# A change to a kernel

A Trainium2 kernel in raw Bass. Each change is traced through the code before it is run; then its result is given, and at the end why.

## The inputs

From the reference program:

~~~python
D_MODEL = 1024
BATCH = 1
SEQ = 512
DEPTH = 2
GRID_W = 64
CTX_LEN = 256
GROUP_W = D_MODEL // 4
D_MIX = 4 * GROUP_W
NA_HEADS = 4
NA_HD = GROUP_W // NA_HEADS
NA_KH = 8
NA_KW = 16
MLA_HEADS = 4
MLA_NOPE = 64
MLA_ROPE = 32
MLA_V = GROUP_W // MLA_HEADS
MLA_Q_RANK = 256
MLA_KV_RANK = 128
DIFF_HEADS = 4
DIFF_V = GROUP_W // DIFF_HEADS
DIFF_QK = DIFF_V // 2
SSD_D_INNER = GROUP_W
SSD_HD = 64
SSD_HEADS = SSD_D_INNER // SSD_HD
SSD_GROUPS = 2
SSD_STATE = 128
SSD_CONV = 5
SSD_CHUNK = 64
SSD_XBC = SSD_D_INNER + 2 * SSD_GROUPS * SSD_STATE
NA_IN = 3 * NA_HEADS * NA_HD
MLA_IN = MLA_Q_RANK + MLA_KV_RANK + MLA_ROPE
DIFF_IN = 2 * DIFF_HEADS * 2 * DIFF_QK + DIFF_HEADS * DIFF_V
SSD_IN = SSD_D_INNER + SSD_XBC + 2 * SSD_HEADS
N_IN = NA_IN + MLA_IN + DIFF_IN + SSD_IN
SPLIT_AT = [NA_IN, NA_IN + MLA_IN, NA_IN + MLA_IN + DIFF_IN]
ROPE_DIM = 32
ROPE_BASE = 10000.0
Q_BLOCK = 128
MOE_GROUPS = 4
MOE_EPG = 4
MOE_EXPERTS = MOE_GROUPS * MOE_EPG
MOE_TOP_K = 2
~~~

The reference program's inputs, by name, type and shape:

~~~text
x: float32 [1, 512, 1024]
c: float32 [1, 1024]
ctx: float32 [1, 256, 1024]
c_ctx: float32 [1024]
w_mod: float32 [2, 1024, 6144]
b_mod: float32 [2, 6144]
g_mix: float32 [2, 1024]
w_in: float32 [2, 1024, 2984]
w_out: float32 [2, 1024, 1024]
na_g_q: float32 [2, 64]
na_g_k: float32 [2, 64]
na_rel_bias: float32 [2, 4, 15, 31]
mla_g_qa: float32 [2, 256]
mla_w_qb: float32 [2, 256, 384]
mla_g_kva: float32 [2, 128]
mla_w_kvb: float32 [2, 128, 512]
mla_g_q: float32 [2, 96]
mla_g_k: float32 [2, 96]
diff_g_q: float32 [2, 32]
diff_g_k: float32 [2, 32]
diff_lambda: float32 [2, 4, 32]
diff_g_sub: float32 [2, 64]
ssd_conv_w: float32 [2, 5, 768]
ssd_conv_b: float32 [2, 768]
ssd_dt_bias: float32 [2, 2, 4]
ssd_a_log: float32 [2, 2, 4]
ssd_d: float32 [2, 2, 4]
ssd_g_norm: float32 [2, 256]
g_ffn: float32 [2, 1024]
moe_w_group: float32 [2, 1024, 4]
moe_b_group: float32 [2, 4]
moe_w_expert: float32 [2, 1024, 16]
moe_b_expert: float32 [2, 16]
moe_w_gate: float32 [2, 16, 1024, 512]
moe_w_up: float32 [2, 16, 1024, 512]
moe_w_down: float32 [2, 16, 512, 1024]
~~~

## The kernel

This version passes the check below. Parts that the changes do not touch are left out, as marked.

~~~python
from contextlib import ExitStack
import math
import numpy as np
import concourse.bass as bass
from concourse import mybir
ALU = mybir.AluOpType
ACT = mybir.ActivationFunctionType
AX = mybir.AxisListType
F32 = mybir.dt.float32
I32 = mybir.dt.int32
P = 128
D = 1024
# ... lines 13 to 17 left out
NT = N // P
# ... lines 19 to 23 left out
HEADS = 4
HD = 64
# ... lines 26 to 37 left out
XM = XBC // P
NEAR = 2 * P
EXP, EPG, GROUPS, FF = 16, 4, 4, 512
FC = FF // P
TOPK = 2
C_ID, C_U, C_L, C_ONE = 0, 128, 256, 384
# ... lines 44 to 53 left out
C_KEY = C_CAP + LAYERS * 2 * EXP
C_SEL = C_KEY + EXP
C_START = C_SEL + 20
C_W = C_START + LAYERS * NBMAX
# ... lines 58 to 64 left out
def rank_items(L):
    r = [(pos, i, min(P, RANK_CAP[L][k] - i * P) // SUB) for pos, k in enumerate(ORDER) for i in range(-(-RANK_CAP[L][k] // P))]
    first = [next(n for n, it in enumerate(r) if it[0] == ORDER.index(k)) if k in ORDER else len(r) for k in range(EXP)]
# ... lines 68 to 80 left out
A_D = A_C + NT * PW
XW = N + 4
A_RAW = A_D + XM * XW
RAWW = XW + 4
A_E = A_RAW + 2 * RAWW
E_W = 8192
A_F = A_E + E_W
F_XB, F_KM, F_KN = 0, 3072, 6144
ARENA = A_F + 9216
M_X = 0
M_GU = [A_B + DC * N, A_B + DC * N + 2 * DC * FF, A_F - 1048]
# ... lines 92 to 99 left out
def constants():
    c = np.zeros((P, C_W), np.float32)
    i = np.arange(P)
    c[:, C_ID:C_ID + P] = np.eye(P)
# ... lines 104 to 117 left out
    c[:, C_SEL:C_SEL + 20] = np.arange(20)[None, :] == i[:, None] % 32
# ... lines 119 to 137 left out
def bc(ap, *free):
    return bass.AP(ap.tensor, ap.offset, [list(ap.ap[0])] + [list(x) for x in free])
# ... lines 140 to 146 left out
def build(nc, io, out):
    st = ExitStack()
    with st:
        sems = {}
        def S(name):
            if name not in sems:
                sems[name] = st.enter_context(nc.semaphore(name))
            return sems[name]
# ... lines 155 to 158 left out
        K = sb("consts", C_W)
# ... lines 160 to 176 left out
        PS = st.enter_context(nc.psum_tensor("ps", [P, 8, 512], F32))
# ... lines 178 to 182 left out
        def ar(off, n):
            return X[:, off:off + n]
# ... lines 185 to 188 left out
        xbcT = ar(A_D, XM * XW).rearrange("p (m n) -> p m n", m=XM)
# ... lines 190 to 192 left out
        kTm = ar(A_F, 4 * N).rearrange("p (h n) -> p h n", h=4)
        qTm = ar(A_F + 4 * N, 4 * N).rearrange("p (h n) -> p h n", h=4)
        kTn = ar(A_E, 4 * N).rearrange("p (h n) -> p h n", h=4)
        qTn = ar(A_E + 4096, 4 * N).rearrange("p (h n) -> p h n", h=4)
        prob_at = [A_F + 8 * N + q * N for q in range(4)] + [A_E + 4 * N, A_E + 4096 + 4 * N]
        gq = ar(A_D, NT * GQ_W).rearrange("p (t d) -> p t d", t=NT)
        xB = ar(A_F + F_XB, NT * 512).rearrange("p (t d) -> p t d", t=NT)
        ident = K[:, C_ID:C_ID + P]
        triU = K[:, C_U:C_U + P]
        triL = K[:, C_L:C_L + P]
        ones = K[:, C_ONE:C_ONE + P]
# ... lines 204 to 229 left out
        MOD_C, MOD_D, MOD_F = [A_C, A_C + 4096, A_C + 8192], A_D, A_F + 4096
        MOD_L = [M_GU[1], M_GU[1] + 4096, M_GU[2], M_GU[2] + 4096, M_D[0]]
        MOD_AT = (MOD_C + [MOD_D] + [MOD_F] + MOD_C + [MOD_F] + [A_C]
                  + [A_C, A_C + 4096, A_F + 4032, A_C + 8192, A_C, A_C + 8192, A_F + 4032] + [M_GU[1], M_GU[1] + 4096] + MOD_L)
# ... lines 234 to 324 left out
        def out_parts(u, o):
            g, h, t = ALLU[u]
            if g == "dif":
                return [(od[:, t + x, HD * h:HD * h + HD], o[:, x * HD:(x + 1) * HD], att_cols(2, u, 0)[:, x:x + 1])
# ... lines 329 to 363 left out
        SU = []
        for L in range(LAYERS):
            o0, o1 = [0, 1, 2, 3, 4, 5], [1, 0, 5, 4, 3, 2]
            SU += [(L, dd, o[i]) for i in range(NT) for dd, o in ((0, o0), (1, o1))]
        YU = [0]
        for L, dd, t in SU:
            YU.append(YU[-1] + (1 if t in out_tiles(L) else 0))
# ... lines 371 to 373 left out
        SUBS = [[(k, q) for k, it in enumerate(ITEMS[L]) for q in range(it[2])] for L in range(LAYERS)]
# ... lines 375 to 377 left out
            return G0[L] + sum(1 for k, _ in SUBS[L] if ITEMS[L][k][0] <= r)
        def first_sub(L, k):
            return SUBS[L].index((k, 0))
        TAIL_G = [n // SUB for n in TAIL_ROWS]
        TAIL_PE = [3 * n + 1 for n in TAIL_G]
        TAIL_DVE = [2 * TAIL_G[0] + 1, 3 * TAIL_G[1] + 1]
        TAIL_ACT = [2 * TAIL_G[0], TAIL_G[1]]
        TAIL_E, TAIL_I = [EXP - 1, 12], [NI[0], 12]
        def ring_e(L, pos):
            return pos + 1 if pos >= TAIL_E[L] else pos
        def ring_i(L, k):
            return k + 1 if k >= TAIL_I[L] else k
        def item_par(L, k):
            return ring_i(L, k) % 2
        def parity_items(L, k):
            return sum(1 for l2 in range(L + 1) for j in range(NI[l2]) if item_par(l2, j) == item_par(L, k) and (l2 < L or j < k))
        def stores(L, par, k):
            return 4 * sum(1 for l2 in range(L + 1) for j in range(NI[l2]) if item_par(l2, j) == par and (l2 < L or j < k))
        def slot_loads(n, L, pos):
            return sum(1 for l2 in range(L + 1) for j in range(EXP - 1)
                       if ring_e(l2, j) % n == ring_e(L, pos) % n and (l2 < L or j <= pos))
        def slot_before(n, L, pos):
            r = ring_e(L, pos) - n
            return None if r == TAIL_E[L] else r - 1 if r > TAIL_E[L] else r
        def tail_at(per, L, lo, i, n):
            return per[L] * i + per[0] * lo + n if L else per[0] * i + n
        def tail_mark(L, what, n):
            order = [("gu", 0), ("gu", 1), ("ht", 0)]
            order += [("gu", 2), ("ht", 1), ("dn", 0), ("ht", 2), ("dn", 1), ("dn", 2)] if TAIL_G[L] == 3 else [("dn", 0), ("ht", 1), ("dn", 1)]
            return 2 * (L + 1) + 2 + order.index((what, n))
        def next_item(L, g):
            k, q = SUBS[L][g]
            n = ITEMS[L][k][2]
            return k + 1 if q == max(n - 2, 0) and k + 1 < NI[L] else None
        OT0 = [0, NT]
        OTN = [NT, NT - CT]
        modrow_at = [(A_F + 8192, A_C + 12288), (A_F + 8128, A_F + 8640), (A_F + 8192, A_F + 8704)]
        silu_c = [ar(A_F + 8704, 32 * DC), ar(A_D + 4096, 32 * DC), ssd[:, 0:32 * DC]]
        def modrow(i):
            return ar(modrow_at[mod_part(i)][i % 2], 512)
        def mod_w(i):
            return ar(MOD_AT[i], 4096)
        rs = ar(A_F + 3264, N)
        wqb = ar(A_D, 768)
        wkvb = ar(A_D + XW, 512)
        sca = A_F + F_KM
        scs = A_F + F_KM + 3328
        nds = A_F + 8 * N
        def cT(t):
            return ar(scs + 384 * (t % 2), 384).rearrange("p (c n) -> p c n", c=3)
        def sq_m(t):
            return ar(scs + 768 + 768 * (t % 2), 768)
        def ncol(L, kind, n=P):
            return cols[0:n, COL_N + 4 * L + kind:COL_N + 4 * L + kind + 1]
        def att_cols(kind, u, k=0, n=4):
            a = 16 * kind + 4 * (u % 4) + (2 * k if ALLU[u][2] < CT else k)
            return att[:, a:a + n]
        def ratio_cols(u, n):
            return att[:, 48 + 2 * (u % 4):48 + 2 * (u % 4) + n]
        sq_dif = ar(A_D + 2048, NT * GW).rearrange("p (t d) -> p t d", t=NT)
        sq_scan = p[:, :, PSQ:PSQ + GW]
        near4 = ar(A_D, HEADS * 2 * NEAR).rearrange("p (h q n) -> p h q n", h=HEADS, q=2)
# ... lines 440 to 445 stand in the diff
            return ar(sca + 256 * (YU[w] % 2), 256)
        def Mall(w):
            return ar(sca + 512 + 512 * (YU[w] % 2), 512)
        def Mb(w, h):
            return Mall(w)[:, h * P:(h + 1) * P]
        def xdt(w):
            return ar(sca + 1536 + 256 * (w % 2), 256)
        def xdte(w):
            return ar(sca + 2048 + 256 * (w % 2), 256)
        def state(dd):
            return ar(sca + 2560 + 256 * dd, 256)
        ytmp = ar(sca + 3072, 256)
        yacc = ar(A_RAW, NT * GW).rearrange("p (t d) -> p t d", t=NT)
        ftok = ar(A_F, 2 * D).rearrange("p (b n) -> p b n", b=2)
        wr = ar(A_F + 2 * D + N, DC * 32).rearrange("p (k n) -> p k n", k=DC)
        RT = A_F + 4 * D
        def r_(off, n):
            return ar(RT + off, n)
        r_lg = r_(0, 120).rearrange("p (t n) -> p t n", t=NT)
        r_oh = [r_(420, 96).rearrange("p (t e) -> p t e", t=NT), r_(516, 96).rearrange("p (t e) -> p t e", t=NT)]
        r_pre = r_(852, (NT + 1) * EXP).rearrange("p (t e) -> p t e", t=NT + 1)
        lgT = ar(A_F + 2 * D, N)
        oh_row = ar(A_F + 6 * D, TOPK * NT * P).rearrange("p (k t n) -> p k t n", k=TOPK, t=NT)
        oh_blk = ar(A_F + 6 * D + TOPK * NT * P, TOPK * NT * NBMAX).rearrange("p (k t n) -> p k t n", k=TOPK, t=NT)
        r_sel = r_(612, 96).rearrange("p (t e) -> p t e", t=NT)
        def r6(k):
            return r_(168 + 6 * k, 6)
        def xg(par):
            return ar(M_X + par * D, D)
        def xT(par):
            return ar(M_X + 2 * D + par * D, D)
        def silu_g(g):
            return ar(M_X + 4 * D + (g % 2) * P, P)
        def hid_g(g):
            return ar(M_X + 4 * D + 2 * P + (g % 2) * P, P)
        def hidT_g(g):
            return ar(M_X + 4 * D + 4 * P + (g % 2) * P, P)
        def ysb(par):
            return ar(M_Y + par * D, D)
        def gu_w(r):
            return ar(M_GU[r % 3], 2 * DC * FF).rearrange("p (k n) -> p k n", k=DC)
        def gate_w(r):
            return gu_w(r)[:, :, 0:FF]
        def up_w(r):
            return gu_w(r)[:, :, FF:2 * FF]
        def down_w(r):
            return ar(M_D[r % 2], FC * D).rearrange("p (k n) -> p k n", k=FC)
        def gate_up_cols(r, c, q):
            return bc(ar(M_GU[r % 3] + 2 * c * FF + q * P, 1), (FF, 2), (1, P))
        def y_item(k):
            return dram["y_rows"][k * P:(k + 1) * P, :]
        def r12(i, k):
            return ar(M_GU[0] + (2 * (i % 4) + k) * D, D)
        def sq_tile(i):
            return ar(M_GU[1] + (i % 2) * D, D).rearrange("p (c n) -> p c n", c=DC)
        def w_diag(k, t):
            n = k * NT + t
            return rows[:, n * P:(n + 1) * P] if n < DC else ar(A_F + 7144 + (n - DC) * P, P)
        restok = ar(A_F, 4 * D).rearrange("p (b n) -> p b n", b=4)
        def residual(t):
            return hT[:, :, t * P:(t + 1) * P]
        gate_sub = ar(M_X + 4 * D + 14 * P, 2 * P)
# ... lines 508 to 524 left out
        def _(sp):
            sp.dma_start(K[:, :], io["consts"]).then_inc(S("tables_in"), 16)
# ... lines 527 to 560 left out
            for L in range(LAYERS):
# ... lines 562 to 597 left out
                sp.dma_start(ar(A_D, HEADS * 2 * NEAR), io["near"][L]).then_inc(S("bias_in"), 16)
# ... lines 599 to 688 left out
        def _(pe):
# ... lines 690 to 718 left out
            def token_roots():
# ... lines 720 to 722 left out
                for bk, (a, b) in enumerate(segs(0)):
                    last = pe.matmul(PS[:, 2 + bk, 0:b - a], ones, rs[:, a:b], start=True, stop=True)
                last.then_inc(S("rs_ps"), 1)
            def in_proj(L):
                k = 0
                for j, ch in enumerate(CH):
                    pe.wait_ge(S(f"win_in{j % 2}"), win_loads(L, j))
                    if ch[0] == "x":
                        for m in range(ch[1], ch[1] + ch[2]):
# ... lines 732 to 734 left out
                            for bk, (a, b) in enumerate(segs(0)):
# ... lines 736 to 776 left out
            def xb_transposes(L, half):
# ... lines 778 to 780 left out
                for t in range(3 * half, 3 * half + 3):
                    if t >= 2:
                        pe.wait_ge(S("xb_ev"), NT * L + t - 1)
                    for q in range(4):
                        last = pe.transpose(PS[:, 6 + t % 2, q * P:(q + 1) * P], xbcT[:, q, xcol(t):xcol(t) + P], ident)
# ... lines 786 to 828 left out
            def attention(L):
# ... lines 830 to 832 left out
                def operands(u, k):
# ... lines 834 to 836 left out
                    if g == "na":
                        return qTn[HD * k:HD * k + HD, h // 2], kTn[HD * k:HD * k + HD, h // 2]
# ... lines 839 to 852 left out
                def score(u, k, piece, last):
                    o, w, qh, kh = piece
                    ins = pe.matmul(PS[:, regions(u)[k] + o // 512, o % 512:o % 512 + w], qh, kh, start=True, stop=True,
                                    skip_group_check=True)
# ... lines 857 to 884 left out
                def keep_clock(b):
                    pe.matmul(PS[:, b, 320:512], ident, K[:, C_ID:C_ID + 192], start=True, stop=True, skip_group_check=True)
                def output(u):
                    g, h, t = ALLU[u]
                    b, o = 6 + O_SLOT[u] % 2, O_COL[u]
                    if (g == "dif" or g == "mla" and h == 0) and o:
                        keep_clock(b)
                    for q in range(len(fills(u))):
                        pe.wait_ge(S(f"at_ev{F_SLOT[u, q] % 2}"), F_SLOT[u, q] // 2 + 1)
                    if g == "na" and t == CT and h == 0:
                        pe.wait_ge(S("vn_in"), 64 * (L + 1))
                    if o == 0:
                        slot(O_SLOT[u])
                        if g == "dif" or g == "mla" and h == 0:
                            keep_clock(b)
                    nk = CT if t < CT else 4 if g == "na" else NT
                    if g == "dif":
                        for tt in range(CT if t < CT else 1):
                            for c in range(nk):
                                last = pe.matmul(PS[:, b, o + tt * HD:o + (tt + 1) * HD], probT(u, 0)[:, c, tt * P:(tt + 1) * P],
                                                 p[:, c, PDV + HD * h:PDV + HD * h + HD], start=(c == 0), stop=(c == nk - 1))
                    else:
                        w = P if t >= CT else 2 * P
                        for c in range(nk):
                            vc = c if c < CT or g == "mla" else CT + NEAR_CHUNKS[t - CT][c - CT]
                            for k in range(2):
                                v0 = (PM if g == "mla" else PNV) + HD * (h + k)
                                last = pe.matmul(PS[HD * k:HD * k + HD, b, o:o + w], p[:, vc, v0:v0 + HD], probT(u, k)[:, c, 0:w],
                                                 start=(c == 0), stop=(c == nk - 1), skip_group_check=True)
                    last.then_inc(S("at_ps"), 1)
                for i in range(n + 3):
                    u = u0 + i
                    nf = len(fills(u - 2)) if 0 <= i - 2 < n else 0
                    if long_unit(L, i):
                        if i == 1:
                            pe.wait_ge(S("pj_ev"), PJ0[L] + len(JOBS[L]))
                        scores_one(u, 0)
                        if i == 1:
                            for n_ in range(KTN[L][3], KTN[L][4]):
                                key_transposes(L, n_)
                            for par in range(2):
                                pe.wait_ge(S(f"kt_ev{par}"), kt_evs(L, 4, par))
                        for q in range((nf + 1) // 2):
                            fill(u - 2, q)
                        scores_one(u, 1)
                        for q in range((nf + 1) // 2, nf):
                            fill(u - 2, q)
                    else:
                        if i < n:
                            scores_pair(u)
                        for q in range(nf):
                            fill(u - 2, q)
                    if i >= 3:
                        output(u - 3)
                pe.wait_ge(S("mix_done"), L + 1)
                pe.wait_ge(S("exp_done"), 2 * (u0 + n))
                tl = out_tiles(L)
                for f, (half, i) in enumerate(FIN[L]):
                    for x in range(4):
                        t, c = tl[i + x // 2], x % 2
                        src = (yacc if half else od)[:, t, c * P:(c + 1) * P]
                        last = pe.transpose(PS[:, f, x * P:(x + 1) * P], src, ident)
                    last.then_inc(S("fin_ps"), 1)
            def scan_sums(L):
                pe.wait_ge(S("xb_ev"), NT * (L + 1))
                pe.wait_ge(S("la_done"), L + 1)
# ... lines 951 to 959 stand in the diff
                if i < n:
                    w = n * L + i
                    _, dd, t = SU[w]
                    if t in out_tiles(L):
# ... lines 964 to 976 stand in the diff
                    w = n * L + i - 1
                    _, dd, t = SU[w]
                    pe.wait_ge(S("xdt_done"), w + 1)
                    if w >= 1:
                        pe.wait_ge(S("state_done"), w)
                    if t in out_tiles(L):
                        pe.wait_ge(S("m_done"), YU[w] + 1)
                        if YU[w] >= 1:
# ... lines 985 to 991 stand in the diff
                                             state(dd)[:, g * P:(g + 1) * P], start=True, stop=True)
                        last.then_inc(S("y_ps"), 1)
                    for g in range(2):
                        last = pe.matmul(PS[:, 6, g * P:(g + 1) * P], xB[:, t, 256 + g * P:256 + (g + 1) * P],
                                         xdte(w)[:, g * P:(g + 1) * P], start=True, stop=True)
                    last.then_inc(S("st_ps"), 1)
            def out_proj(L):
                for par in range(2):
                    pe.wait_ge(S(f"at_ev{par}"), slots_before(L, par))
                    pe.wait_ge(S(f"fin_ev{par}"), (FIN0[L] + len(FIN[L])) // 2)
                pe.wait_ge(S("wo_in"), 48 * (L + 1))
                for n in range(STEPS):
                    q, m = n // DC, n % DC
                    a, b = OUT_SEGS[L][q]
                    if n >= 2:
                        pe.wait_ge(S("op_ev"), STEPS * L + n - 1)
                    for c in range(DC):
                        last = pe.matmul(PS[:, 4 + n % 2, 0:b - a], wo(c, m), oT[:, c, a:b], start=(c == 0), stop=(c == DC - 1))
                    last.then_inc(S("op_ps"), 1)
                    if n >= 2:
                        mid_sums(L, n - 2)
                    if L == 0 and n in MOD_WITH_OUT:
                        i = MOD_WITH_OUT[n]
                        if i > MOD_P:
                            mod_columns(i - 1)
                        mod_job(i)
                if L == 0:
                    mod_columns(MOD_ROUTE - 1)
                mid_sums(L, STEPS - 2)
                logits(L, 0)
                mid_sums(L, STEPS - 1)
                fill_clock(4, 4)
                logits(L, 1)
            def mid_sums(L, n):
                q, m = n // DC, n % DC
                a, b = OUT_SEGS[L][q]
                pe.wait_ge(S("sq_done"), sq_base(L, 1) + n + 1)
                pe.matmul(PS[:, 6 + q, 0:b - a], ones, sq2[:, n % 2, 0:b - a], start=(m == 0), stop=(m == DC - 1)
                          ).then_inc(S("sq_used"), 1)
            def logits(L, q):
                a, b = OUT_SEGS[L][q]
                pe.wait_ge(S("wr_in"), 32 * (L + 1))
                for c in range(DC):
                    pe.wait_ge(S("fT_ready"), STEPS * L + DC * q + c + 1)
                    g = c % 4
                    last = pe.matmul(PS[32 * g:32 * g + 32, 6 + q, 0:b - a], wr[:, c, :], aT[:, c, a:b], start=(c < 4), stop=(c >= 4),
                                     skip_group_check=True)
                last.then_inc(S("lgT_ps"), 1)
            def fill_clock(n, bank=7):
                for _ in range(n):
                    pe.matmul(PS[:, bank, :], ident, K[:, C_ID:C_ID + 512], start=True, stop=True)
            def route_and_rows(L):
                tl = out_tiles(L)
                t0, T = tl[0], len(tl)
                pe.wait_ge(S("lgT_ev"), L + 1)
                for t in tl:
                    last = pe.matmul(PS[:, 4, t * 20:(t + 1) * 20], lgT[:, t * P:(t + 1) * P], K[:, C_SEL:C_SEL + 20], start=True, stop=True,
                                     skip_group_check=True)
                last.then_inc(S("lg_ps"), 1)
                for i, t in enumerate(tl):
                    if i == T - 2 + L:
                        fill_clock(3)
# ... lines 1054 to 1065 left out
                if L == LAYERS - 1:
                    fill_clock(4)
                    for i, t in enumerate(tl[:2]):
                        residual_rows(i, t)
                    pe.wait_ge(S("ftok_a"), OT0[L] + T + 2)
                    for c in range(DC):
                        g = mod4[:, L, 40 + c, 0:1]
                        q = c // 2
                        last = pe.matmul(PS[32 * q:32 * q + 32, 2, (c % 2) * P:(c % 2 + 1) * P], bc(g, (0, 32)), ident,
                                         start=True, stop=True, skip_group_check=True)
# ... lines 1076 to 1080 left out
                if L == LAYERS - 1:
                    pe.wait_ge(S("gates_ready"), 1)
                    for i, t in enumerate(tl[2:], 2):
# ... lines 1084 to 1087 left out
                for n_, (k, t) in enumerate(jobs_):
# ... lines 1089 to 1095 left out
            def ranks(L):
                t0, T = out_tiles(L)[0], OTN[L]
                pe.wait_ge(S("sel_done"), L + 1)
                pe.matmul(PS[:, 5, t0 * EXP:NT * EXP], triU, r_sel[:, t0:, :], start=True, stop=False, skip_group_check=True)
                pe.matmul(PS[:, 5, t0 * EXP:NT * EXP], ones, r_pre[:, 0:T, :], start=False, stop=True, skip_group_check=True)
                pe.matmul(PS[:, 5, NT * EXP:(NT + 1) * EXP], ones, r_pre[:, T, :], start=True, stop=True).then_inc(S("rank_ps"), 1)
# ... lines 1102 to 1225 left out
            def combine():
# ... lines 1227 to 1231 left out
                def tile_sums(t):
                    pe.wait_ge(S("sq_done"), sq_base(1, 0) + t + 1)
                    for c in range(DC):
                        last = pe.matmul(PS[:, 1 + 2 * (t % 2), (t // 2) * P:(t // 2 + 1) * P], ones, sq_tile(t)[:, c, :], start=(c == 0),
                                         stop=(c == DC - 1), skip_group_check=True)
                    last.then_inc(S("sq_used"), 1)
                pe.wait_ge(S("diag_ready"), 1)
                for t in range(NT):
# ... lines 1240 to 1242 left out
                    for c in range(DC):
                        for k in range(TOPK):
                            last = pe.matmul(PS[:, 4 + 2 * (t % 2) + c // 4, (c % 4) * P:(c % 4 + 1) * P],
                                             r12(t, k)[:, c * P:(c + 1) * P], w_diag(k, t), start=(k == 0), stop=(k == TOPK - 1),
                                             skip_group_check=True)
# ... lines 1248 to 1275 left out
        def _(act):
# ... lines 1277 to 1348 left out
            def in_proj(L):
                act.wait_ge(S("pads_ready"), L + 1)
                for m in range(XM + 1):
# ... lines 1352 to 1360 left out
                    if m:
                        act.wait_ge(S("conv_done"), XM * L + m)
                        act.activation(xbcT[:, m - 1, :], xbcT[:, m - 1, :], ACT.Silu).then_inc(S("xbc_ready"), 1)
                for k, (j, t) in enumerate(JOBS[L]):
# ... lines 1365 to 1401 left out
            def seg_exp(L, i):
                w = 2 * NT * L + i
                if SU[w][2] in out_tiles(L):
                    act.wait_ge(S("front_done"), YU[w] + 1)
                    act.activation(Mall(w), Mall(w), ACT.Exp).then_inc(S("seg_exp"), 1)
            def latent_evac(L, o):
# ... lines 1408 to 1413 left out
                else:
                    kv = PS[:, 7, :].rearrange("p (h d) -> p h d", h=HEADS)
                    mk = p[:, t, PMK:PMK + 384].rearrange("p (h d) -> p h d", h=HEADS)
                    act.activation(mk[:, :, HD:MLA_D], bc(p[:, t, PM + 384:PM + 385], (0, HEADS), (1, DQK)), ACT.Copy)
                    act.activation(mk[:, :, 0:HD], kv[:, :, 0:HD], ACT.Copy)
                    act.activation(p[:, t, PM:PM + 256].rearrange("p (h d) -> p h d", h=HEADS), kv[:, :, HD:2 * HD], ACT.Copy
# ... lines 1420 to 1453 left out
            def stats(L, k):
                t0 = out_tiles(L)[0]
                ss3 = ss[:, :].rearrange("p (t h) -> p t h", t=NT)
                if k == NDK_SQ[L]:
                    act.wait_ge(S("m_norm"), L + 1)
                    act.wait_ge(S("pj_ev"), PJ0[L] + Q_AT)
                    for q, a in enumerate((PNK, PDK)):
# ... lines 1461 to 1545 left out
            def rows_and_route(L):
# ... lines 1547 to 1563 left out
                if L == LAYERS - 1:
                    for i, t in enumerate(out_tiles(L)[:2]):
# ... lines 1566 to 1568 left out
                    for i, t in enumerate(out_tiles(L)[2:], 2):
# ... lines 1570 to 1650 left out
        def _(dve):
# ... lines 1652 to 1708 left out
            def conv(L):
                for m in range(XM):
                    dve.wait_ge(S("raw_ready"), XM * L + m + 1)
                    o = xbcT[:, m, :]
# ... lines 1713 to 1737 left out
            def rotate(v, tmp, nh):
                x1, x2 = v[:, :, :, 0:16], v[:, :, :, 16:32]
                cosb = bc(K[:, C_COS:C_COS + 1], (16, 4), (0, nh), (1, 16))
                sinb = bc(K[:, C_SIN:C_SIN + 1], (16, 4), (0, nh), (1, 16))
# ... lines 1742 to 1763 left out
            def latent_heads(L, i):
# ... lines 1765 to 1768 left out
                for half in range(2):
# ... lines 1770 to 1780 left out
                    if i == 8 + 4 * half:
                        for q, name in enumerate(("mla_g_q", "mla_g_k")):
                            last = dve.tensor_tensor(v[:, :, 4 * q:4 * q + 4, HD:MLA_D], v[:, :, 4 * q:4 * q + 4, HD:MLA_D],
                                                     bc(row(name, HD, DQK), (0, 3), (0, 4), (1, DQK)), mul)
                        link(last)
            def nd_norm(L, q):
# ... lines 1787 to 1799 left out
                dve.tensor_scalar(r[:, :, 0:4], r[:, :, 0:4], 1.0 / HD, EPS, mul, ALU.add)
# ... lines 1801 to 1803 left out
                if q:
                    dve.tensor_scalar(r[:, :, 0:4], r[:, :, 0:4], HD ** -0.5, None, mul)
# ... lines 1806 to 1809 left out
                dve.tensor_tensor(vn, vn, over(r[:, :, 0:4], HD), mul).then_inc(S("nq_norm" if q else "nk_norm"), 1)
# ... lines 1811 to 1819 left out
            def attention(L):
# ... lines 1821 to 1888 left out
                for i in range(n + 3):
# ... lines 1890 to 1893 left out
                            for n_ in range(KTN[L][3] + 1, KTN[L][4], 2):
                                key_evac(L, n_)
                            lambda_value()
                        if i < n:
                            maximum(u, k)
                        if long_unit(L, i):
                            for q in range((nf + 1) // 2 * k, (nf + 1) // 2 if k == 0 else nf):
                                fill_evac(u - 2, q)
                    if not long_unit(L, i):
                        for q in range(nf):
                            fill_evac(u - 2, q)
                    if i >= 3 and i <= n + 2 and O_COL[u - 3]:
                        output(u - 3)
                    if 1 <= i <= n:
                        normalise(u - 1)
                    if i >= 3 and O_COL[u - 3] == 0:
                        output(u - 3)
                    if i == 2:
                        dve.wait_ge(S("z_silu"), L + 1)
                        dve.wait_ge(S("pj_ev"), PJ0[L] + len(JOBS[L]))
                        dve.wait_ge(S("scan_done"), L + 1)
                        dve.tensor_tensor(ys, ys, gq[:, t0:, GQ_Z:GQ_Z + GW], mul).then_inc(S("fin_in"), 1)
                    if i == 3:
                        dve.wait_ge(S("fin_in"), 2 * L + 1)
                        dve.tensor_tensor(sq_scan[:, t0:], ys, ys, mul).then_inc(S("fin_in"), 1)
                    if i == 4:
                        dve.wait_ge(S("fin_in"), 2 * L + 2)
                        dve.tensor_tensor(ys, ys, bc(row("ssd_g_norm"), (0, NT - t0), (1, 256)), mul).then_inc(S("fin_g"), 1)
                    if i == FIN_AT[L]:
                        dve.wait_ge(S("fin_in"), 2 * L + 2)
                        dve.tensor_reduce(f3[:, :, 4], sq_scan[:, t0:], AX.X, ALU.add)
                    if i == FIN_AT[L] + 1:
                        dve.wait_ge(S("fin_sq"), L + 1)
                        link(dve.tensor_reduce(f3[:, :, 0:4], heads(sq_dif[:, t0:], 4), AX.X, ALU.add))
                        dve.tensor_scalar(f3[:, :, 0:4], f3[:, :, 0:4], 1.0 / HD, EPS, mul, ALU.add)
                        dve.tensor_scalar(f3[:, :, 4:5], f3[:, :, 4:5], 1.0 / GW, EPS, mul, ALU.add).then_inc(S("var_f"), 1)
                    if i == FIN_AT[L] + 3:
                        dve.wait_ge(S("sqrt_f"), L + 1)
                        link(dve.reciprocal(ss[:, 5 * t0:30], ss[:, 5 * t0:30]))
                        dve.tensor_scalar(f3[:, :, 0:4], f3[:, :, 0:4], 1.0 - LAM_INIT[L], None, mul).then_inc(S("fin_r"), 1)
                for f in range(1, len(FIN[L]), 2):
                    dve.wait_ge(S("fin_ps"), FIN0[L] + f + 1)
                    dve.tensor_copy(fin_dst(L, f), PS[:, f, :].rearrange("p (t c n) -> p t c n", t=2, c=2)).then_inc(S("fin_ev1"), 1)
            def scan(L):
                la, dt, cum, tot, toend, ecum, etot, x_, u_, w_ = [ssd[:, k * 48:(k + 1) * 48] for k in range(10)]
                la3, dt3, cum3, tot3, toend3, ecum3, etot3 = [sv(k) for k in range(7)]
                ul = out_tiles(L)
                dve.wait_ge(S("rows_in"), 16 * (L + 1))
                dve.wait_ge(S("pj_ev"), PJ0[L] + NT)
                link(dve.tensor_tensor(sv(7), p[:, :, PDT:PDT + 8], bc(row("ssd_dt_bias"), (0, NT), (1, 8)), ALU.add))
                link(dve.tensor_scalar(u_, x_, -1.0, None, mul))
                dve.tensor_tensor(u_, u_, x_, ALU.min).then_inc(S("sp_in"), 1)
                dve.wait_ge(S("sp_out"), 2 * L + 1)
                dve.tensor_scalar(w_, u_, 1.0, None, ALU.add).then_inc(S("sp_in"), 1)
                dve.wait_ge(S("sp_out"), 2 * L + 2)
                link(dve.tensor_scalar(cum, w_, -1.0, 1e-7, ALU.add, ALU.max))
                link(dve.reciprocal(cum, cum))
                link(dve.tensor_tensor(cum, cum, u_, mul))
                link(dve.tensor_tensor(dt, dt, cum, mul))
                link(dve.tensor_scalar(w_, w_, 1.0, None, ALU.is_equal))
                link(dve.tensor_tensor(w_, w_, u_, mul))
                link(dve.tensor_tensor(dt, dt, w_, ALU.max))
# ... lines 1956 to 1962 stand in the diff
                latent_stats(L)
                dve.wait_ge(S("cum_ps"), L + 1)
# ... lines 1965 to 1970 stand in the diff
                dve.tensor_copy(w_, cum).then_inc(S("cum_done"), 1)
                dve.wait_ge(S("cum_done"), L + 1)
                def hp(v2):
                    return v2.rearrange("p (h d) -> p h d", h=HEADS)
                def front(w):
                    _, dd, t = SU[w]
                    if t in ul:
                        dve.wait_ge(S("rg_ps"), YU[w] + 1)
                        yp = YU[w] % 2
# ... lines 1980 to 1989 stand in the diff
                        dve.wait_ge(S("st_ps"), w - 1)
                    link(dve.tensor_tensor(hp(xdt(w)), hp(xB[:, t, 0:256]), bc(dt3[:, t, 4 * dd:4 * dd + 4], (1, 4), (0, HD)), mul))
                    dve.tensor_tensor(hp(xdte(w)), hp(xdt(w)), bc(toend3[:, t, 4 * dd:4 * dd + 4], (1, 4), (0, HD)), mul
                                      ).then_inc(S("xdt_done"), 1)
                    if t in ul:
                        dve.wait_ge(S("seg_exp"), YU[w] + 1)
                        dve.wait_ge(S("xdt_done"), w + 1)
                        m4 = Mall(w).rearrange("p (g h n) -> p g h n", g=2, h=2)
                        dve.tensor_tensor(m4, m4, bc(GMb(w), (P, 2), (0, 2), (1, P)), mul).then_inc(S("m_done"), 1)
                def back(w):
                    _, dd, t = SU[w]
                    if t in ul:
                        dve.wait_ge(S("y_ps"), YU[w] + 1)
                        yp = YU[w] % 2
                        link(dve.tensor_tensor(hp(ytmp), hp(PS[:, 3, 256:512]), bc(ecum3[:, t, 4 * dd:4 * dd + 4], (1, 4), (0, HD)), mul))
# ... lines 2005 to 2013 stand in the diff
                    dve.tensor_tensor(state(dd), PS[:, 6, 0:256], state(dd), ALU.add).then_inc(S("state_done"), 1)
                    dve.wait_ge(S("state_done"), w + 1)
                w0 = 2 * NT * L
                for i in range(2 * NT + 1):
                    if i < 2 * NT:
                        front(w0 + i)
                    if i:
                        back(w0 + i - 1)
                    latent_heads(L, i)
                rotate(heads(p[:, CT:, PMQ:PMQ + 768], 8)[:, :, :, HD:MLA_D], scs, 8).then_inc(S("m_norm"), 1)
                t0 = ul[0]
                nt = NT - t0
                y = yacc[:, t0:]
                link(dve.tensor_tensor(sc[:, 16:20], row("ssd_d", 0, 4), row("ssd_d", 4, 4), ALU.add))
                xs = xB[:, t0:, 0:256]
                tmp = ar(sca, nt * 256)
                link(dve.tensor_tensor(tmp.rearrange("p (t h d) -> p t h d", t=nt, h=4), heads(xs, 4),
                                       bc(sc[:, 16:20], (0, nt), (1, 4), (0, HD)), mul))
                tmp3 = tmp.rearrange("p (t d) -> p t d", t=nt)
                dve.tensor_tensor(y, y, tmp3, ALU.add).then_inc(S("scan_done"), 1)
            def out_proj(L):
                def update(n):
                    m = n % DC
                    a, b = OUT_SEGS[L][n // DC]
                    dve.wait_ge(S("op_ps"), STEPS * L + n + 1)
                    for s, a2, b2 in streams(tok_lo(L), N):
                        c0, c1 = max(a, a2), min(b, b2)
                        if c0 < c1:
                            last = dve.scalar_tensor_tensor(out=hT[:, m, c0:c1], in0=PS[:, 4 + n % 2, c0 - a:c1 - a],
                                                            scalar=mod4[:, L, 16 + m, s:s + 1], in1=hT[:, m, c0:c1], op0=mul, op1=ALU.add)
                    last.then_inc(S("op_ev"), 1)
                def variance(q):
                    a, b = OUT_SEGS[L][q]
                    dve.wait_ge(S("sq_used"), sq_base(L, 1) + DC * (q + 1))
                    dve.tensor_scalar(rs[:, a:b], PS[:, 6 + q, 0:b - a], 1.0 / D, EPS, mul, ALU.add).then_inc(S("var_done"), 1)
                def inverse(q):
                    a, b = OUT_SEGS[L][q]
                    dve.wait_ge(S("sqrt_done"), var_base(L, 1) + q + 1)
                    link(dve.reciprocal(rs[:, a:b], rs[:, a:b]))
                def scaled(q, c):
                    a, b = OUT_SEGS[L][q]
                    dve.wait_ge(S("op_ev"), STEPS * L + DC * q + c + 1)
                    dve.tensor_tensor(aT[:, c, a:b], hT[:, c, a:b], rs[:, a:b], mul).then_inc(S("nrm_x"), 1)
                dve.wait_ge(S("fin_ps"), FIN0[L] + len(FIN[L]))
                dve.memset(wr[:, :, 20:32], 0.0)
                for n in range(STEPS):
                    update(n)
                    if L == 0 and n in MOD_WITH_OUT:
                        if MOD_WITH_OUT[n] > MOD_P:
                            mod_sum(MOD_WITH_OUT[n] - 1)
                        mod_evac(MOD_WITH_OUT[n])
                    if n == 9:
                        variance(0)
                    if n == 10:
                        inverse(0)
                    for c in RMS_SEG0.get(n, []):
                        scaled(0, c)
                if L == 0:
                    mod_sum(MOD_ROUTE - 1)
                variance(1)
                dve.wait_ge(S("lgT_ps"), 2 * L + 1)
                a, b = OUT_SEGS[L][0]
# ... lines 2076 to 2079 left out
            def route(L):
# ... lines 2081 to 2096 left out
                def first_max(v, w, mx, tmp, oh):
                    link(dve.tensor_reduce(mx, v, AX.X, ALU.max))
                    link(dve.tensor_tensor(tmp, v, bc(mx, (1, T), (0, w)), ALU.is_equal))
                    link(dve.tensor_tensor(tmp, tmp, bc(K[:, C_DEC:C_DEC + 1], (0, T), (1, w)), mul))
# ... lines 2101 to 2130 left out
                ids = K[:, C_BLK:C_BLK + 1]
                link(dve.scalar_tensor_tensor(out=key, in0=cnt, scalar=32.0, in1=K[:, C_KEY:C_KEY + EXP], op0=mul, op1=ALU.add))
# ... lines 2133 to 2142 left out
                link(dve.tensor_tensor(t32, bc(oh, (EXP, EXP), (0, 2), (1, EXP)),
                                       bc(K[:, C_CAP + 2 * EXP * L:C_CAP + 2 * EXP * L + 1], (0, EXP), (EXP, 2), (1, EXP)), mul))
# ... lines 2145 to 2150 left out
                link(dve.tensor_tensor(c7, bc(over, (1, EXP), (0, NOV_J)), bc(K[:, a:a + 1], (0, EXP), (1, NOV_J)), ALU.is_gt))
                link(dve.tensor_reduce(nov, c7, AX.X, ALU.add))
                link(dve.tensor_tensor(t16, K[:, C_TRI:C_TRI + EXP * EXP].rearrange("p (e j) -> p e j", e=EXP),
# ... lines 2154 to 2176 left out
                blocks_b = bc(K[:, C_BLK:C_BLK + 1], (0, TOPK), (0, T), (1, NBMAX))
                a = C_START + L * NBMAX
                link(dve.tensor_tensor(ob, bc(dst, (NT, TOPK), (1, T), (0, NBMAX)), bc(K[:, a:a + 1], (0, TOPK), (0, T), (1, NBMAX)), ALU.is_ge))
# ... lines 2180 to 2186 left out
                link(dve.tensor_tensor(ob, ob, bc(K[:, C_TOK + t0:C_TOK + t0 + 1], (0, TOPK), (1, T), (0, NBMAX)), mul))
                dve.tensor_tensor(orow, bc(dst, (NT, TOPK), (1, T), (0, P)), bc(K[:, C_BLK:C_BLK + 1], (0, TOPK), (0, T), (1, P)),
# ... lines 2189 to 2321 left out
            for i, t in enumerate(out_tiles(1)):
# ... lines 2323 to 2330 left out
        def _(pool):
            pool.memset(zt[:, :], 0.0).then_inc(S("zeros"), 1)
            for L in range(LAYERS):
# ... lines 2334 to 2337 left out
                yd4 = yd.rearrange("p t (h d) -> p t h d", h=HEADS)
                pool.tensor_tensor(yd4, yd4, bc(row("diff_g_sub"), (0, NT - t0), (0, HEADS), (1, HD)), ALU.mult).then_inc(S("fin_g"), 1)
# ... lines 2340 to 2343 left out
                pool.tensor_tensor(yd4, yd4, bc(f3[:, :, 0:4], (5, NT - t0), (1, 4), (0, HD)), ALU.mult).then_inc(S("mix_done"), 1)
# ... lines 2345 to 2373 left out
                for i, t in enumerate(out_tiles(L)):
# ... lines 2375 to 2383 left out
def kernel(**inputs):
# ... lines 2385 to 2390 left out
    rel = _np.asarray(inputs["na_rel_bias"]).reshape(LAYERS, HEADS, ROFF * COFF)
# ... lines 2392 to 2404 left out
    gn = _np.ones((P, LAYERS, 4), _np.float32)
    for q, nm in enumerate(("mla_g_k", "mla_g_q")):
        gn[0:HD, :, q] = _np.asarray(inputs[nm])[:, 0:HD].T
    for q, nm in enumerate(("na_g_k", "na_g_q")):
# ... lines 2409 to 2417 left out
~~~

## The check

Each version is built for the chip and then run in the instruction-level simulator with its race detector on. The run must end, and the outputs must be finite and agree with the reference within bounds. A version can fail by a data race, a semaphore race, a deadlock, NaN or inf, wrong values, a read of memory that it has not written, or a refusal by the build. The simulator fills memory that was never written with NaN and refuses most reads of bytes that still belong to an earlier tile.

## Change 1, to the kernel above

~~~diff
--- before.py
+++ after.py
@@ -440,6 +440,8 @@
         wo_at = [A_E + c * D for c in range(3)] + [A_E + 4096 + c * D for c in range(3)] + [A_D, A_D + D]
         def wo(c, m):
             return ar(wo_at[c] + m * P, P)
+        la_cols = ar(A_F + 8704, 2 * P).rearrange("p (d h r) -> p d h r", d=2, h=HEADS)
+        cum_rows = ar(A_F + 8704 + 2 * P, P)
         def sv(k):
             return ssd[:, k * 48:(k + 1) * 48].rearrange("p (t h) -> p t h", t=NT)
         def GMb(w):
@@ -951,9 +953,12 @@
                 la = sv(0)
                 pe.matmul(PS[:, 7, 0:24], triU, la[:, :, 0:4], start=True, stop=True)
                 pe.matmul(PS[:, 7, 24:48], triL, la[:, :, 4:8], start=True, stop=True)
-                pe.matmul(PS[:, 7, 48:96], ones, la, start=True, stop=True).then_inc(S("cum_ps"), 1)
+                pe.matmul(PS[:, 7, 48:96], ones, la, start=True, stop=True)
+                for dd, tri in enumerate((triU, triL)):
+                    last = pe.matmul(PS[:, 7, P:2 * P], la_cols[:, dd].rearrange("p h r -> p (h r)"), tri, start=(dd == 0), stop=(dd == 1),
+                                     skip_group_check=True)
+                last.then_inc(S("cum_ps"), 1)
             def scan_step(L, i):
-                la = sv(0)
                 n = 2 * NT
                 if i == 0:
                     pe.wait_ge(S("cum_done"), L + 1)
@@ -964,13 +969,13 @@
                         if YU[w] >= 1:
                             pe.wait_ge(S("front_done"), YU[w])
                         yp = YU[w] % 2
-                        tri = triU if dd == 0 else triL
+                        r = C_SEL + NT * dd + t
                         for h in range(HEADS):
-                            pe.matmul(PS[:, yp, h * P:(h + 1) * P], bc(la[:, t, dd * 4 + h:dd * 4 + h + 1], (0, P)), tri,
+                            pe.matmul(PS[:, h, yp * P:(yp + 1) * P], bc(K[32 * h:32 * h + 32, r:r + 1], (0, P)), cum_rows[32 * h:32 * h + 32],
                                       start=True, stop=True)
                         x0 = xcol(t)
                         for g in range(2):
-                            last = pe.matmul(PS[:, 2, g * P:(g + 1) * P], xbcT[:, 2 + g, x0:x0 + P],
+                            last = pe.matmul(PS[:, 2, 256 + g * P:256 + (g + 1) * P], xbcT[:, 2 + g, x0:x0 + P],
                                              xbcT[:, 4 + g, x0:x0 + P], start=True, stop=True)
                         last.then_inc(S("rg_ps"), 1)
                 if i >= 1:
@@ -985,7 +990,7 @@
                             pe.wait_ge(S("y_done"), YU[w])
                         x0 = xcol(t)
                         for h in range(HEADS):
-                            pe.matmul(PS[:, 3, h * HD:(h + 1) * HD], Mb(w, h), xdt(w)[:, h * HD:(h + 1) * HD],
+                            pe.matmul(PS[:, 0, 256 + h * HD:256 + (h + 1) * HD], Mb(w, h), xdt(w)[:, h * HD:(h + 1) * HD],
                                       start=True, stop=True)
                         for g in range(2):
                             last = pe.matmul(PS[:, 3, 256 + g * P:256 + (g + 1) * P], xbcT[:, 4 + g, x0:x0 + P],
@@ -1956,7 +1961,11 @@
                 link(dve.tensor_scalar(x_, x_, 0.0, None, ALU.max))
                 link(dve.tensor_tensor(dt, dt, x_, ALU.add))
                 link(dve.tensor_tensor(la3, dt3, bc(sc[:, 8:16], (0, NT), (1, 8)), mul))
-                dve.tensor_scalar(la, la, -1.0, None, mul).then_inc(S("la_done"), 1)
+                link(dve.memset(la_cols, 0.0))
+                link(dve.tensor_scalar(la, la, -1.0, None, mul))
+                for dd in range(2):
+                    last = dve.tensor_copy(la_cols[:, dd, :, NT * dd:NT * dd + NT].rearrange("p h r -> p r h"), la3[:, :, 4 * dd:4 * dd + 4])
+                last.then_inc(S("la_done"), 1)
                 for dd in range(2):
                     last = dve.memset(state(dd), 0.0)
                 link(last)
@@ -1965,6 +1974,7 @@
                 pc = PS[:, 7, 0:96]
                 for dd in range(2):
                     dve.tensor_copy(cum3[:, :, 4 * dd:4 * dd + 4], pc[:, 24 * dd:24 * dd + 24].rearrange("p (t h) -> p t h", t=NT))
+                dve.tensor_copy(cum_rows, PS[:, 7, P:2 * P])
                 link(dve.tensor_copy(tot, pc[:, 48:96]))
                 dve.tensor_tensor(toend, tot, cum, ALU.subtract).then_inc(S("cum_in"), 1)
                 dve.wait_ge(S("cum_exp"), L + 1)
@@ -1980,10 +1990,10 @@
                         tri = triU if dd == 0 else triL
                         if YU[w] >= 2:
                             dve.wait_ge(S("y_ps"), YU[w] - 1)
-                        dve.tensor_tensor(GMb(w).rearrange("p (g n) -> p g n", g=2), PS[:, 2, 0:256].rearrange("p (g n) -> p g n", g=2),
+                        dve.tensor_tensor(GMb(w).rearrange("p (g n) -> p g n", g=2), PS[:, 2, 256:512].rearrange("p (g n) -> p g n", g=2),
                                           bc(tri, (0, 2), (1, P)), mul)
                         for h in range(HEADS):
-                            last = dve.tensor_scalar(Mb(w, h), PS[:, yp, h * P:(h + 1) * P],
+                            last = dve.tensor_scalar(Mb(w, h), PS[:, h, yp * P:(yp + 1) * P],
                                                      cum3[:, t, 4 * dd + h:4 * dd + h + 1], 0.0, ALU.subtract, ALU.min)
                         last.then_inc(S("front_done"), 1)
                     if w >= 2:
@@ -2005,9 +2015,9 @@
                         acc = yacc[:, t]
                         if (L, 1 - dd, t) in SU[2 * NT * L:w]:
                             link(dve.tensor_tensor(acc, acc, ytmp, ALU.add))
-                            dve.tensor_tensor(acc, PS[:, 3, 0:256], acc, ALU.add).then_inc(S("y_done"), 1)
+                            dve.tensor_tensor(acc, PS[:, 0, 256:512], acc, ALU.add).then_inc(S("y_done"), 1)
                         else:
-                            dve.tensor_tensor(acc, PS[:, 3, 0:256], ytmp, ALU.add).then_inc(S("y_done"), 1)
+                            dve.tensor_tensor(acc, PS[:, 0, 256:512], ytmp, ALU.add).then_inc(S("y_done"), 1)
                         dve.wait_ge(S("y_done"), YU[w] + 1)
                     dve.wait_ge(S("st_ps"), w + 1)
                     link(dve.tensor_tensor(hp(state(dd)), hp(state(dd)), bc(etot3[:, t, 4 * dd:4 * dd + 4], (1, 4), (0, HD)), mul))
~~~

### Trace

1. The diff, in order.
   - Helpers: `la_cols` at A_F+8704, 256 wide, and `cum_rows` at A_F+8960, 128 wide, are new SBUF names.
   - `scan_sums`: adds two accumulating matmuls into bank 7, columns 128:256, and moves the `cum_ps` increment to the last of them.
   - `scan_step` front part: drops `la`. The row broadcast now uses a 32-row selector and `cum_rows`. Its output moves from bank yp to banks 0..3, columns yp*128. G moves from bank 2, 0:256 to bank 2, 256:512.
   - `scan_step` back part: the intra-chunk product moves from bank 3, 0:256 to bank 0, 256:512.
   - DVE `scan`: memset and two copies fill `la_cols`, and `la_done` moves to the last copy.
   - DVE after `cum_ps`: copies bank 7, 128:256 to `cum_rows`.
   - DVE `front` and `back`: the reads follow the new banks.

2. Do the new buffers fit? ARENA = A_F + 9216. `la_cols` ends at A_F+8960 and `cum_rows` at A_F+9088, so both are inside. The neighbour below is `scs` = A_F+3072+3328 = A_F+6400, and `sq_m(1)` ends at 6400+768+1536 = 8704, exactly where `la_cols` starts. `silu_c[0]` sits at A_F+8704 and `modrow` part 1 covers A_F+8640..9152. Their use relative to the scan is in omitted lines, so that overlap can be neither closed nor claimed.

3. Are the sums right? `la_cols` viewed as (h r) is 4*32 = 128 columns. For dd=0, r is 0..5, and for dd=1, r is 6..11. The rest is zero from `link(dve.memset(la_cols, 0.0))`. The matmul `la_cols[:, dd]` by `tri` gives output partition 32h+r. Each direction adds zero to the rows of the other. The first has start=True and the second start=False over the same columns, so the second adds onto the bits the first set. The start clears bits in all of bank 7, but columns 0:96 were finished groups and clearing bits keeps data. The values match `cum` transposed.

4. Is the selector legal and right? `C_SEL` holds `np.arange(20) == i % 32`, and r = NT*dd+t is at most 11, below 20. On partitions 32h..32h+31 column r is one at row 32h+r only. The broadcast stationary is 32 by 128 and the moving operand is `cum_rows[32*h:32*h+32]`, both starting at 32h. The result is row 32h+r on all 128 output partitions. Four row tiles write four different banks, so the Trainium skill's PSUM page rule against two row tiles sharing a bank is kept.

5. Is `cum_rows` written before PE reads it? The DVE copy precedes the linked `tot` copy and the later `cum_done` increment, and PE waits `cum_done` at i == 0. `la_cols` is ready through `la_done` on the last copy, which PE awaits in `scan_sums`. The memset is linked before the copies. These orders hold.

6. Do the DVE reads and PE writes use matching columns? For head h the write and the read are both bank h, yp*128. For G both are bank 2, 256:512. For the intra product both are bank 0, 256:512, and the inter product stays in bank 3, 256:512. With yp = 0 or 1 the rows take columns 0:256, so no bytes overlap. Starts of complete single-matmul groups destroy only bits, not data. Values are therefore as intended.

7. Bytes are disjoint, but banks are now shared. Which engine orders exist? Take a middle trip in which i, i-1 and i-2 all have output tiles, for example L=0, i=3, w=3, with YU[3]=3 if all six tiles are output as `OTN[0] = NT` says.
   PE at step 3:
   - waits `front_done` >= 3, that is, front(2) done;
   - writes rows of w=3 into banks 0..3 and G into bank 2, then increments `rg_ps` to 4;
   - waits `xdt_done` >= 3, `state_done` >= 2, `m_done` >= 3, `y_done` >= 2;
   - writes y(2): four matmuls in bank 0, 256:512, and two in bank 3, 256:512.

   DVE runs front(2), back(1), latent_heads(2), front(3), back(2). Everything PE awaits for y(2) is met by front(2) and back(1), all before front(3).

8. What holds front(3) away from y(2)? front(3) waits `rg_ps` >= 4, which fires before the y(2) matmuls are issued. Its other wait is `y_ps` >= YU-1 = 2, which covers y(0) and y(1) only. It then reads G from bank 2 and, through `PS[:, h, yp * P:(yp + 1) * P]`, banks 0, 1, 2, 3. PE is free to write bank 0 and bank 3 for y(2) meanwhile. Nothing orders the pair: `y_ps` = 3 is first awaited in back(2), after front(3). Before the change, front(3) read banks 1 and 2 while y(2) wrote bank 3, so no bank was shared.

9. The earliest such trip: at i=1, PE writes rows for w=1 and then y(0) into banks 0 and 3 after `m_done` >= 1. front(1) has YU=1 and so no `y_ps` wait at all; after `rg_ps` >= 2 it reads banks 0..3. The same overlap exists at the start.

10. Second place: back against the next rows. After front(3) raises `front_done` to 4, PE step 4 may write rows of w=4 into banks 0..3. DVE then does xdt, m, and back(2), which reads `PS[:, 3, 256:512]` and `PS[:, 0, 256:512]`. PE at step 4 awaits only `front_done` >= 4 before those writes, not `y_done` >= 3. This is a second unordered write and read in banks 0 and 3.

11. Do these accesses share quadrants? All outputs cover 128 partitions, so every quadrant is common. The Trainium skill's PSUM page states that a TensorE write and a VectorE read in one bank and quadrant at once raise a collision error, even at disjoint columns, and that guarding must be by bank. The hazard is thus real, not merely a matter of addresses.

12. Last trips: at i=12 there are no new rows, and PE writes y(11) with DVE only in back(11), which waits `y_ps`. That trip is clean. In layer 1, only trips whose tiles are in `out_tiles(1)` count, and consecutive ones there repeat step 8.

13. Weighing: the arithmetic, shapes, space and semaphore counts hold, and no wait loses its increment. The faults ranked by first meeting are y(0) against front(1) in banks 0 and 3, then back(w-1) against the rows of w+1 in the same banks. The forecast is a PSUM bank conflict between PE and DVE. The remaining doubt is whether the detector judges by bank or by bytes.

Verdict before the run: it fails with a data race (chance of passing: 14 in 100).

### Result

The version failed with a data race.

~~~text
PsumBankConflict: PSUM bank conflict (core 0): DVE READ(ps) and the earlier PE WRITE(ps) both use PSUM bank 0, partitions 0-31, and nothing orders them: the earlier instruction is PE instruction #389 and engine DVE is only synchronized with PE instructions through #385.
Prior Instruction I-1645 :  PE Matmult out=[dt.float32@ps_set+448:[[4096, 128], [1, 64]]] in=[dt.float32@arena_set+38616:[[43032, 128], [1, 64]], dt.float32@arena_set+37784:[[43032, 128], [1, 128]]] start_tensor_calc=True stop_tensor_calc=True tile_size=(128, 128) tile_position=(0, 0) 
Current Instruction I-14923 : DVE TensorScalarPtr out=[dt.float32@arena_set+37912:[[43032, 128], [1, 128]]] in=[dt.float32@ps_set+128:[[4096, 128], [1, 128]], dt.float32@ssd_set+108:[[480, 128], [1, 1]], 0] op0=AluOpType.subtract reverse0=False op1=AluOpType.min reverse1=False apply_transpose=False is_tensor_scalar_addr=False is_scalar_tensor_tensor=False is_tensor_tensor_scan=False negate_second_output=False 
~~~

## Trying a fix

Steps 9 and 10 found it. PE #389 writes y(0), head 3, at ps_set+448; DVE in front(1) reads ps_set+128, also bank 0, and is ordered only through #385. The repair tried here orders both pairings: y(w-1) before front(w), and back(w-2) before rows(w).

~~~diff
--- before.py
+++ after.py
@@ -969,4 +969,6 @@
                         if YU[w] >= 1:
                             pe.wait_ge(S("front_done"), YU[w])
+                        if i >= 1 and YU[w - 1] >= 1:
+                            pe.wait_ge(S("y_done"), YU[w - 1])
                         yp = YU[w] % 2
                         r = C_SEL + NT * dd + t
@@ -1989,6 +1991,6 @@
                         yp = YU[w] % 2
                         tri = triU if dd == 0 else triL
-                        if YU[w] >= 2:
-                            dve.wait_ge(S("y_ps"), YU[w] - 1)
+                        if YU[w] >= 1:
+                            dve.wait_ge(S("y_ps"), YU[w])
                         dve.tensor_tensor(GMb(w).rearrange("p (g n) -> p g n", g=2), PS[:, 2, 256:512].rearrange("p (g n) -> p g n", g=2),
                                           bc(tri, (0, 2), (1, P)), mul)
~~~

`front(w)` now follows every earlier y product, and the rows of w follow every back read of an issued product. Neither closes a cycle: y(w-1) needs only `front(w-1)` and `back(w-2)`, and PE already made the `y_done` wait later in the same trip. The remaining risk is left-out code: other users of banks 0 to 3 just before or after the scan, and the buffers near A_F+8704. Chance of passing: 77 in 100.

The patched version passed the check.

The run confirms that the two waits together clear the check; neither was run alone, and the patched version was not run on a chip. The patch cures the fault: it orders both pairings by bank. It gives up the overlap of `front(w)` with y(w-1), the G read included, though G shares no bank with y. "PE already made the `y_done` wait" holds only where w-1 has an output tile; elsewhere `state_done` covers `back(w-2)`.

## Why change 1 failed

The Trainium skill's PSUM page decides it: a TensorE write and a VectorE read need ordering per bank and quadrant, not per column. Before the change, rows alternated between banks 0 and 1 under `front_done`, G had bank 2 and y bank 3 under `y_done`. The page measures collisions as error 1004 with mostly wrong reads, so a chip would be harmed when the accesses coincide (not run).

The trace in hindsight. Step 9 decided it, with the very pair reported; steps 7 and 8 built the argument. Step 2's list of overlaps is incomplete: the second row of `modrow` part 2, A_F+8704..9216, overlaps too, and so does `prob_at[3]`, which starts at A_F+8448 with N = 768 and reaches A_F+9216 if it is N wide, as the spacing of `prob_at` suggests. Step 2's overlap question rested on left-out lines. The patched version leaves `la_cols` and `cum_rows` where the change put them and passes, so the check finds no fault in that overlap. The result settles step 13's doubt: the check judges by bank. Step 10's second fault, back(w-2) against the rows of w in banks 0 and 3, follows from the code; the one failing run stopped at the first pair, and the patched version orders both, so no run showed the second by itself.

To carry over. When PSUM outputs are repacked so that two stages share banks, list for each bank and quadrant every access of PE, DVE and ScalarE, and check that the waits order each pair from two different engines, even where the columns are disjoint. Test the first pipeline trips, where guarded waits such as `if YU[w] >= 2` are skipped.
